# A change to a kernel

A Trainium2 kernel in Tile. Each change is traced through the code before it is run; then its result is given, and at the end why.

## The inputs

From the reference program:

~~~python
D_MODEL = 1024
BATCH = 1
SEQ = 1024
DEPTH = 1
CHUNK = 64
D_MIX = D_MODEL
D_MLSTM = D_MIX // 2
D_POOL = D_MIX - D_MLSTM
N_MLSTM_HEADS = 4
HEAD_DIM = D_MLSTM // N_MLSTM_HEADS
POOL_WINDOWS = (2, 4, 8, 16)
N_POOL_GROUPS = len(POOL_WINDOWS)
POOL_GROUP_DIM = D_POOL // N_POOL_GROUPS
CONV_WIDTH = 4
D_FF = 4 * D_MODEL
OFF_Q = 0
OFF_K = OFF_Q + D_MLSTM
OFF_V = OFF_K + D_MLSTM
OFF_G = OFF_V + D_MLSTM
OFF_O = OFF_G + 2 * N_MLSTM_HEADS
OFF_P = OFF_O + D_MLSTM
D_IN = OFF_P + D_POOL
ALPHA = (2.0 * DEPTH) ** 0.25
BETA = (8.0 * DEPTH) ** -0.25
LN_EPS = 1e-5
kernel_name = "hymba_mlstm_multiscale_pool_deepnorm"
_first_inputs = setup_inputs
_narrow_inputs = setup_inputs
~~~

The reference program's inputs, by name, type and shape:

~~~text
x: float32 [1, 1024, 1024]
w_in: float32 [1, 1024, 2568]
b_gate: float32 [1, 8]
w_conv: float32 [1, 4, 1024]
hn_g: float32 [1, 512]
w_pool: float32 [1, 4, 128, 128]
pool_scale: float32 [1, 512]
w_out: float32 [1, 1024, 1024]
ln1_g: float32 [1, 1024]
ln1_b: float32 [1, 1024]
w_ff1: float32 [1, 1024, 4096]
w_ff2: float32 [1, 4096, 1024]
ln2_g: float32 [1, 1024]
ln2_b: float32 [1, 1024]
~~~

## The kernel

This version passes the check below.

~~~python
import math
from contextlib import ExitStack
import concourse.bass as bass
import concourse.tile as tile
from concourse import mybir
from concourse._compat import with_exitstack
from concourse.masks import make_identity
F32 = mybir.dt.float32
F32R = mybir.dt.float32r
I32 = mybir.dt.int32
AF = mybir.ActivationFunctionType
ALU = mybir.AluOpType
P = 128
ALPHA = 2.0 ** 0.25
EPS = 1e-5
NEG = -1.0e30
@with_exitstack
def trunk_layer(ctx: ExitStack, tc: tile.TileContext, x, w_in, b_gate, w_conv, hn_g,
                w_pool, pool_scale, w_out, ln1_g, ln1_b, w_ff1, w_ff2, ln2_g, ln2_b, out):
    nc = tc.nc
    pe, act, dve, pool, sp = nc.tensor, nc.scalar, nc.vector, nc.gpsimd, nc.sync
    x, out = x[0], out[0]
    w_in, b_gate, w_conv, hn_g = w_in[0], b_gate[0:1], w_conv[0], hn_g[0:1]
    w_pool, pool_scale, w_out = w_pool[0], pool_scale[0], w_out[0]
    w_ff1, w_ff2 = w_ff1[0], w_ff2[0]
    S, D = x.shape
    DFF = w_ff1.shape[1]
    KB = D // P
    NH = 4
    HT = 512
    TT = HT // P
    OQ, OK, OV, OO, OP = 0, 512, 1024, 1544, 2056
    const = ctx.enter_context(tc.tile_pool(name="const", bufs=1))
    bigp = ctx.enter_context(tc.tile_pool(name="bigp", bufs=64))
    wp = ctx.enter_context(tc.tile_pool(name="wp", bufs=12))
    rawp = ctx.enter_context(tc.tile_pool(name="rawp", bufs=5))
    small = ctx.enter_context(tc.tile_pool(name="small", bufs=2))
    ps_mm = ctx.enter_context(tc.tile_pool(name="ps_mm", bufs=4, space=bass.MemoryType.PSUM))
    ps_ml = ctx.enter_context(tc.tile_pool(name="ps_ml", bufs=2, space=bass.MemoryType.PSUM))
    ps_tr = ctx.enter_context(tc.tile_pool(name="ps_tr", bufs=2, space=bass.MemoryType.PSUM))
    dram = ctx.enter_context(tc.tile_pool(name="dram", bufs=2, space=bass.MemoryType.DRAM))
    cnt = [0]
    anchor = [None]
    def nm(s):
        cnt[0] += 1
        return f"{s}_{cnt[0]}"
    def big(shape, dt=F32, name="b"):
        return bigp.tile(shape, dt, tag="big", name=nm(name))
    def sml(shape, tag, bufs=2):
        return small.tile(shape, F32, tag=tag, name=nm(tag), bufs=bufs)
    def mmps(shape):
        return ps_mm.tile(shape, F32, tag="mm", name=nm("mm"))
    def mlps(shape):
        return ps_ml.tile(shape, F32, tag="ml", name=nm("ml"))
    def trps(shape):
        return ps_tr.tile(shape, F32, tag="tr", name=nm("tr"))
    def split(hi, lo, src):
        act.copy(hi, src)
        dve.tensor_tensor(lo, src, hi.bitcast(F32), ALU.subtract)
    def after(ins, anchor):
        tc.add_manual_dep(
            ins.ins, anchor.ins.name,
            mybir.DependencyInfo(mybir.DependencyClass.NoSync, mybir.DependencyReason.DATA),
            reason="start of the load")
    def wpiece(src, n, before=None):
        raw = rawp.tile([P, 2, n], F32, tag="raw", name=nm("raw"))
        sp.dma_start(raw, src)
        if before is not None:
            before()
        hi = wp.tile([P, 2, n], F32R, tag="w", name=nm("whi"))
        lo = wp.tile([P, 2, n], F32R, tag="w", name=nm("wlo"))
        split(hi, lo, raw)
        return hi, lo
    def wcols(w, c0, n, lo=0, hi=KB // 2, split_after=None):
        ps = []
        for i in range(lo, hi):
            src = w[2 * i * P:2 * (i + 1) * P, c0:c0 + n].rearrange("(two p) c -> p two c", p=P)
            ps.append(wpiece(src, n, split_after))
        return ps
    def mm3(ps, lh, ll, rh, rl, start, stop):
        pe.matmul(ps, lhsT=lh, rhs=rh, start=start, stop=False)
        pe.matmul(ps, lhsT=lh, rhs=rl, start=False, stop=False)
        return pe.matmul(ps, lhsT=ll, rhs=rh, start=False, stop=stop)
    clock = [0]
    tasks = []
    def later(lag, fn):
        tasks.append((clock[0] + lag, len(tasks), fn))
    def tick(n=1):
        for _ in range(n):
            clock[0] += 1
            while True:
                due = [t for t in tasks if t is not None and t[0] <= clock[0]]
                if not due:
                    break
                t = min(due)
                tasks[t[1]] = None
                t[2]()
    ident = const.tile([P, P], F32, name="ident")
    make_identity(nc, ident)
    ones = const.tile([1, P], F32, name="ones")
    pool.memset(ones, 1.0)
    zcol = const.tile([16, 1], F32, name="zcol")
    pool.memset(zcol, 0.0)
    tri = big([P, P], name="tri")
    pool.memset(tri, 1.0)
    pool.affine_select(out=tri, in_=tri, pattern=[[1, P]], compare_op=ALU.is_ge, fill=0.0,
                       base=0, channel_multiplier=-1)
    mask = big([P, P], name="mask")
    pool.memset(mask, 0.0)
    pool.affine_select(out=mask, in_=mask, pattern=[[1, P]], compare_op=ALU.is_ge, fill=NEG,
                       base=0, channel_multiplier=-1)
    rcnt = const.tile([P, 16], F32, name="rcnt")
    for t in range(16):
        pool.memset(rcnt[:, t:t + 1], 1.0 / (t + 1))
    xraw = {}
    def load_x(jp, hc):
        raw = rawp.tile([P, 2, 512], F32, tag="raw", name=nm("xraw"))
        sp.dma_start(raw, x[2 * jp * P:(2 * jp + 2) * P, hc * 512:(hc + 1) * 512]
                     .rearrange("(two p) c -> p two c", p=P))
        xraw[jp, hc] = raw
    xT = {}
    def xT_alloc(hf):
        for kb in range(KB):
            xT[hf, kb] = (big([P, HT], F32R, "xTh"), big([P, HT], F32R, "xTl"))
    def x_transpose(hf, j, hc):
        raw = xraw[hf * 2 + j, hc]
        for kp in range(2 * hc, 2 * hc + 2):
            ps = trps([P, 2, 2, P])
            for a in range(2):
                kc = (2 * kp + a) % 4
                for b in range(2):
                    pe.transpose(ps[:, a, b, :], raw[:, b, kc * P:(kc + 1) * P], ident)
            for a in range(2):
                hi, lo = xT[hf, 2 * kp + a]
                split(hi[:, 2 * j * P:(2 * j + 2) * P], lo[:, 2 * j * P:(2 * j + 2) * P],
                      ps[:, a].rearrange("p b t -> p (b t)"))
    xT_alloc(0)
    load_x(0, 0)
    with tc.manual_schedule(engines={mybir.EngineType.Activation, mybir.EngineType.DVE}):
        w_first = wcols(w_in, OO, 512, 0, 1, split_after=lambda: x_transpose(0, 0, 0))
        load_x(0, 1)
        w_first += wcols(w_in, OO, 512, 1, 2, split_after=lambda: x_transpose(0, 0, 1))
    w_first += wcols(w_in, OO, 512, 2, 4)
    bg = const.tile([P, 8], F32, name="bg")
    pool.dma_start(bg, b_gate.to_broadcast([P, 8]))
    hng = big([P, 512], name="hng")
    pool.dma_start(hng, hn_g.to_broadcast([P, 512]))
    prow = big([36, P], name="prow")
    pool.dma_start(prow[0:32, :], w_conv.rearrange("j (b p) -> (j b) p", p=P))
    pool.dma_start(prow[32:36, :], pool_scale.rearrange("(b p) -> b p", p=P))
    ps = trps([P, 36])
    pe.transpose(ps, prow, ident[:36, :36])
    pcol = const.tile([P, 36], F32, name="pcol")
    dve.tensor_copy(pcol, ps)
    wpl = big([P, 4, P], name="wpl")
    pool.dma_start(wpl, w_pool.rearrange("g c d -> c g d"))
    wph, wpll = big([P, 4, P], F32R, "wph"), big([P, 4, P], F32R, "wpll")
    split(wph, wpll, wpl)
    qkc = const.tile([P, 8, 3], F32, name="qkc")
    pc = const.tile([P, 4, 15], F32, name="pc")
    pool.memset(qkc, 0.0)
    pool.memset(pc, 0.0)
    mst = const.tile([1, 4], F32, name="mst")
    pool.memset(mst, 0.0)
    og, v1, qT, kT, gt, yTp, yTm = {}, {}, {}, {}, {}, {}, {}
    def o_evac(c, ps):
        og[c] = big([P, 512], name="og")
        src = ps
        if c >= TT:
            act.copy(og[c], ps)
            src = og[c]
        def gate():
            act.activation(og[c], src, AF.Sigmoid)
            pool.tensor_tensor(og[c], og[c], hng, ALU.mult)
        if c < TT:
            gate()
        else:
            later(6, gate)
    def proj_o(hf):
        w = w_first if hf == 0 else wcols(w_in, OO, 512)
        for jp in range(TT // 2):
            js = (2 * jp, 2 * jp + 1)
            if hf == 0 and jp == 1:
                for hc in range(2):
                    load_x(1, hc)
                    x_transpose(0, 1, hc)
            pss = [mmps([P, 512]) for _ in js]
            for kb in range(KB):
                wh, wl = w[kb // 2]
                for j, ps in zip(js, pss):
                    s = slice(j * P, (j + 1) * P)
                    mm3(ps, xT[hf, kb][0][:, s], xT[hf, kb][1][:, s],
                        wh[:, kb % 2, :], wl[:, kb % 2, :], kb == 0, kb == KB - 1)
                if kb == 3:
                    tick()
            for j, ps in zip(js, pss):
                o_evac(hf * TT + j, ps)
            tick()
    def proj_vg(hf):
        w = wcols(w_in, OV, 520)
        gt[hf] = sml([P, TT, 8], "gt")
        for j in range(TT):
            c = hf * TT + j
            s = slice(j * P, (j + 1) * P)
            v1[c] = big([P, 4, 129], name="v1")
            pool.memset(v1[c][:, :, 128:129], 1.0)
            parts = ((0, 256), (256, 264))
            pss = [mmps([P, 264]) for _ in parts]
            for kb in range(KB):
                wh, wl = w[kb // 2]
                for ps, (c0, n) in zip(pss, parts):
                    mm3(ps[:, :n], xT[hf, kb][0][:, s], xT[hf, kb][1][:, s],
                        wh[:, kb % 2, c0:c0 + n], wl[:, kb % 2, c0:c0 + n], kb == 0, kb == KB - 1)
            for part, ps in enumerate(pss):
                act.copy(v1[c][:, 2 * part:2 * part + 2, 0:128],
                         ps[:, 0:256].rearrange("p (h d) -> p h d", d=P))
            dve.tensor_tensor(gt[hf][:, j, :], pss[1][:, 256:264], bg, ALU.add)
            tick()
    def chan_mm(hf, w, cbs):
        pss = [mmps([P, HT]) for _ in cbs]
        for kb in range(KB):
            wh, wl = w[kb // 2]
            for cb, ps in zip(cbs, pss):
                s = slice(cb * P, (cb + 1) * P)
                anchor[0] = mm3(ps, wh[:, kb % 2, s], wl[:, kb % 2, s], xT[hf, kb][0], xT[hf, kb][1],
                                kb == 0, kb == KB - 1)
            if kb == 3:
                tick()
        return pss
    def proj_qk(hf, which, w=None):
        w = w or wcols(w_in, (OQ, OK)[which], 512)
        dst = (qT, kT)[which]
        for j in range(TT):
            dst[hf * TT + j] = big([P, 4, P], name="qk")
        for cp in (0, 2):
            for cb, ps in zip((cp, cp + 1), chan_mm(hf, w, (cp, cp + 1))):
                b = 4 * which + cb
                u = big([P, HT + 3], name="u")
                dve.tensor_copy(u[:, 0:3], qkc[:, b, :])
                act.copy(u[:, 3:], ps)
                if hf == 0:
                    dve.tensor_copy(qkc[:, b, :], u[:, HT:HT + 3])
                a = big([P, HT], name="cv")
                dve.tensor_scalar(a, u[:, 0:HT], pcol[:, b:b + 1], None, op0=ALU.mult)
                for j in range(1, 4):
                    dve.scalar_tensor_tensor(a, u[:, j:j + HT], pcol[:, 8 * j + b:8 * j + b + 1], a,
                                             op0=ALU.mult, op1=ALU.add)
                for j in range(TT):
                    act.activation(dst[hf * TT + j][:, cb, :], a[:, j * P:(j + 1) * P], AF.Silu)
            tick()
        return w
    def pool_mean(hf, g, ps):
        win = 2 << g
        u = big([P, HT + 15], name="pu")
        pool.tensor_copy(u[:, 0:15], pc[:, g, :])
        act.copy(u[:, 15:], ps)
        if hf == 0:
            pool.tensor_copy(pc[:, g, :], u[:, HT:HT + 15])
        sa = big([P, HT + 15], name="ps")
        dve.tensor_tensor(sa[:, 1:], u[:, 1:], u[:, :HT + 14], ALU.add)
        step = 2
        while step < win:
            sb = big([P, HT + 15], name="ps")
            lo = 2 * step - 1
            dve.tensor_tensor(sb[:, lo:], sa[:, lo:], sa[:, lo - step:HT + 15 - step], ALU.add)
            sa = sb
            step *= 2
        if hf == 0:
            tmp = sml([P, 16], "ptmp", 1)
            pool.tensor_tensor(tmp[:, :win], sa[:, 15:15 + win], rcnt[:, :win], ALU.mult)
            pool.tensor_tensor(tmp[:, :win], tmp[:, :win], u[:, 15:15 + win], ALU.subtract)
        d = sa[:, 15:]
        dve.scalar_tensor_tensor(d, d, 1.0 / win, u[:, 15:], op0=ALU.mult, op1=ALU.subtract)
        if hf == 0:
            pool.tensor_copy(d[:, :win], tmp[:, :win])
        dh, dl = big([P, HT], F32R, "dh"), big([P, HT], F32R, "dl")
        dve.tensor_copy(dh, d)
        dve.tensor_tensor(dl, d, dh.bitcast(F32), ALU.subtract)
        return dh, dl
    def pool_map(hf, g, dh, dl):
        yp = mlps([P, HT])
        mm3(yp, wph[:, g, :], wpll[:, g, :], dh, dl, True, True)
        sc = pcol[:, 32 + g:33 + g]
        yh, yl = big([P, HT], F32R, "yph"), big([P, HT], F32R, "ypl")
        act.activation(yh, yp, AF.Copy, scale=sc)
        dve.scalar_tensor_tensor(yl, yp, sc, yh.bitcast(F32), op0=ALU.mult, op1=ALU.subtract)
        yTp[hf, g] = (yh, yl)
    def proj_p(hf):
        w = wcols(w_in, OP, 512)
        for gp in (0, 2):
            for g, ps in zip((gp, gp + 1), chan_mm(hf, w, (gp, gp + 1))):
                d = pool_mean(hf, g, ps)
                later(4, lambda g=g, d=d: pool_map(hf, g, *d))
            tick()
    G = {}
    def gates_stages(hf):
        g8 = gt[hf]
        iv, fv = g8[:, :, 0:4], g8[:, :, 4:8]
        v3 = lambda t: t.rearrange("p (c h) -> p c h", h=4)
        af, u, lnu, t1 = (sml([P, 16], n) for n in ("g_af", "g_u", "g_ln", "g_t1"))
        lf = sml([P, 16], "g_lf")
        ab = sml([P, 2, 16], "g_ab")
        dve.scalar_tensor_tensor(v3(af), fv, -1.0, fv, op0=ALU.mult, op1=ALU.min)
        act.activation(af, af, AF.Exp)
        dve.tensor_scalar(u, af, 1.0, None, op0=ALU.add)
        act.activation(lnu, u, AF.Ln)
        dve.scalar_tensor_tensor(t1, u, -1.0, af, op0=ALU.add, op1=ALU.subtract)
        dve.reciprocal(u, u)
        dve.tensor_tensor(t1, t1, u, ALU.mult)
        dve.tensor_tensor(t1, lnu, t1, ALU.subtract)
        dve.scalar_tensor_tensor(v3(lf), fv, 0.0, v3(t1), op0=ALU.min, op1=ALU.subtract)
        yield
        pa = trps([P, 16])
        pe.matmul(pa, lhsT=tri, rhs=lf, start=True, stop=True)
        dve.tensor_copy(ab[:, 0, :], pa)
        dve.tensor_tensor(v3(ab[:, 1, :]), iv, v3(ab[:, 0, :]), ALU.subtract)
        yield
        pt = trps([16, 2, P])
        for i in range(2):
            pe.transpose(pt[:, i, :], ab[:, i, :], ident)
        abT = big([16, 2, P], name="g_abT")
        dve.tensor_copy(abT, pt)
        cm = big([16, P], name="g_cm")
        dve.tensor_tensor_scan(cm, zcol.to_broadcast([16, P]), abT[:, 1, :], -3.0e38, op0=ALU.add, op1=ALU.max)
        yield
        pr = trps([1, 2, 16])
        pe.transpose(pr[:, 0, :], abT[:, 0, P - 1:P], ident[:16, :16])
        pe.transpose(pr[:, 1, :], cm[:, P - 1:P], ident[:16, :16])
        row = sml([1, 2, 16], "g_row")
        dve.tensor_copy(row, pr)
        dve.tensor_tensor(row[:, 1, :], row[:, 1, :], row[:, 0, :], ALU.add)
        m = sml([1, 20], "g_m")
        gm = sml([1, 16], "g_gm")
        dve.tensor_copy(m[:, 0:4], mst)
        for c in range(TT):
            s, s2 = slice(4 * c, 4 * c + 4), slice(4 * c + 4, 4 * c + 8)
            dve.tensor_tensor(gm[:, s], row[:, 0, s], m[:, s], ALU.add)
            dve.tensor_tensor(m[:, s2], gm[:, s], row[:, 1, s], ALU.max)
        dve.tensor_copy(mst, m[:, 16:20])
        rr = sml([1, 2, 16], "g_rr")
        dve.tensor_tensor(rr[:, 0, :], row[:, 0, :], m[:, 4:20], ALU.subtract)
        dve.tensor_tensor(rr[:, 1, :], gm, m[:, 4:20], ALU.subtract)
        yield
        pb = trps([P, 2, 16])
        pe.matmul(pb.rearrange("p a b -> p (a b)"), lhsT=ones, rhs=rr.rearrange("p a b -> p (a b)"),
                  start=True, stop=True)
        so, ep = sml([P, 16], "g_so"), sml([P, 16], "g_ep")
        act.activation(so, pb[:, 1, :], AF.Exp)
        dve.tensor_tensor(ep, ab[:, 1, :], pb[:, 0, :], ALU.add)
        act.activation(ep, ep, AF.Exp)
        pm = trps([16, 1])
        pe.transpose(pm, m[:, 0:16], ident[:1, :1])
        mp = sml([16, 1], "g_mp")
        dve.tensor_copy(mp, pm)
        gs = big([16, 2, P], name="g_gs")
        dve.tensor_scalar(gs[:, 0, :], cm, mp, -1.0, op0=ALU.max, op1=ALU.mult)
        act.activation(gs[:, 1, :], gs[:, 0, :], AF.Exp, bias=mp)
        th = big([16, P], name="g_th")
        dve.scalar_tensor_tensor(th, gs[:, 0, :], 0.5 * math.log(P), abT[:, 0, :],
                                 op0=ALU.add, op1=ALU.subtract)
        act.activation(th, th, AF.Exp)
        yield
        pth = trps([P, 16])
        pe.transpose(pth, th, ident[:16, :16])
        thr = sml([P, 16], "g_thr")
        dve.tensor_copy(thr, pth)
        dr = dram.tile([2, 16, P], F32, tag="bounce", name=nm("bounce"))
        act.dma_start(dr.rearrange("a r t -> r a t"), gs)
        G[hf] = dict(so=so, ep=ep, b=ab, thr=thr, dr=dr)
    def gates(hf):
        st = gates_stages(hf)
        for lag in (0, 2, 3, 5, 6, 8):
            later(lag, lambda: next(st, None))
    def rsqrt_eps(v, n):
        w, y, t = (sml([P, n], f"r{n}_{i}") for i in "wyt")
        dve.tensor_scalar(w, v, EPS, None, op0=ALU.add)
        dve.tensor_scalar(y.bitcast(I32), w.bitcast(I32), 1, None, op0=ALU.logical_shift_right)
        dve.tensor_scalar(y.bitcast(I32), y.bitcast(I32), -1, 0x5F3759DF, op0=ALU.mult, op1=ALU.add)
        dve.tensor_scalar(w, w, -0.5, None, op0=ALU.mult)
        for _ in range(3):
            if n == 1:
                dve.scalar_tensor_tensor(t, y, y, w, op0=ALU.mult, op1=ALU.mult)
            else:
                dve.tensor_tensor(t, y, y, ALU.mult)
                dve.tensor_tensor(t, t, w, ALU.mult)
            dve.scalar_tensor_tensor(y, t, 1.5, y, op0=ALU.add, op1=ALU.mult)
        return y
    C = big([P, 4, 129], name="C")
    def mlstm_stages(c):
        hf, j = divmod(c, TT)
        g = G[hf]
        last = c == S // P - 1
        ng = big([P, 4, P], name="ng")
        si = big([P, 4, P], name="si") if c else None
        for i, t in ((0, ng), (1, si))[:2 if c else 1]:
            src = g["dr"][i, 4 * j:4 * j + 4, :]
            sp.dma_start(t.rearrange("p h t -> p (h t)"),
                         src.rearrange("h t -> (h t)").unsqueeze(0).to_broadcast([P, 512]))
        pool.tensor_tensor(ng, ng, mask.unsqueeze(1).to_broadcast([P, 4, P]), ALU.add)
        for h in range(4):
            act.activation(ng[:, h, :], ng[:, h, :], AF.Exp, bias=g["b"][:, 1, 4 * j + h:4 * j + h + 1])
        yield
        q, k, v = qT[c], kT[c], v1[c]
        ps = mlps([P, 4, P])
        for h in range(4):
            pe.matmul(ps[:, h, :], lhsT=k[:, h, :], rhs=q[:, h, :], start=True, stop=True)
        dve.tensor_tensor(ng, ng, ps, ALU.mult)
        if c:
            pool.tensor_tensor(si, si, q, ALU.mult)
        if not last:
            pk = trps([P, 4, P])
            for h in range(4):
                pe.transpose(pk[:, h, :], k[:, h, :], ident)
            kt = big([P, 4, P], name="kt")
            act.copy(kt, pk)
            vs = big([P, 4, 129], name="vs")
            pool.tensor_tensor(vs, v, g["ep"][:, 4 * j:4 * j + 4].unsqueeze(2).to_broadcast([P, 4, 129]),
                               ALU.mult)
        yield
        o = big([P, 4, 129], name="o")
        for hp in range(2):
            po = mlps([P, 2, 129])
            for i in range(2):
                h = 2 * hp + i
                if c:
                    pe.matmul(po[:, i, :], lhsT=si[:, h, :], rhs=C[:, h, :], start=True, stop=False)
                pe.matmul(po[:, i, :], lhsT=ng[:, h, :], rhs=v[:, h, :], start=(c == 0), stop=True)
            act.copy(o[:, 2 * hp:2 * hp + 2, :], po)
        if not last:
            for hp in range(2):
                pcl = mlps([P, 2, 129])
                for i in range(2):
                    h = 2 * hp + i
                    pe.matmul(pcl[:, i, :], lhsT=kt[:, h, :], rhs=vs[:, h, :], start=True, stop=True)
                if c == 0:
                    dve.tensor_copy(C[:, 2 * hp:2 * hp + 2, :], pcl)
                else:
                    for i in range(2):
                        h = 2 * hp + i
                        dve.scalar_tensor_tensor(C[:, h, :], C[:, h, :],
                                                 g["so"][:, 4 * j + h:4 * j + h + 1], pcl[:, i, :],
                                                 op0=ALU.mult, op1=ALU.add)
        r, st, mv, w = sml([P, 4], "n_r"), sml([P, 4, 6], "n_st"), sml([P, 4, 2], "n_mv"), sml([P, 4], "n_w")
        den = o[:, :, 128]
        dve.scalar_tensor_tensor(r, den, -1.0, den, op0=ALU.mult, op1=ALU.max)
        dve.tensor_tensor(r, r, g["thr"][:, 4 * j:4 * j + 4], ALU.max)
        dve.reciprocal(r, r)
        for h in range(4):
            dve.bn_stats(st[:, h, :], o[:, h, 0:128])
            dve.bn_aggr(mv[:, h, :], st[:, h, :])
        dve.tensor_tensor(w, mv[:, :, 1], r, ALU.mult)
        dve.tensor_tensor(w, w, r, ALU.mult)
        w = rsqrt_eps(w, 4)
        dve.tensor_tensor(w, w, r, ALU.mult)
        y = big([P, 4, P], name="y")
        for h in range(4):
            dve.tensor_scalar(y[:, h, :], o[:, h, 0:128], mv[:, h, 0:1], w[:, h:h + 1],
                              op0=ALU.subtract, op1=ALU.mult)
        dve.tensor_tensor(y.rearrange("p h d -> p (h d)"), y.rearrange("p h d -> p (h d)"), og[c], ALU.mult)
        yield
        pt = trps([P, 4, P])
        for h in range(4):
            pe.transpose(pt[:, h, :], y[:, h, :], ident)
        yh, yl = big([P, 4, P], F32R, "ymh"), big([P, 4, P], F32R, "yml")
        split(yh, yl, pt)
        yTm[c] = (yh, yl)
    def mlstm(hf):
        for i in range(TT):
            st = mlstm_stages(hf * TT + i)
            for lag in (max(2 * i - 2, 0), 2 * i + (i == 0), 2 * i + 2, 2 * i + 4):
                later(lag, lambda st=st: next(st, None))
    def layer_norm(z, gb, bb, spread=0, parts=2):
        cuts = [(0, 0), (0, 256), (1, 0), (1, 256)] if parts == 4 else [(0, 0), (1, 0)]
        n = 1024 // parts
        st, mv = sml([P, parts, 6], f"l_st{parts}"), sml([P, 2], "l_mv")
        for i, (e, o) in enumerate(cuts):
            dve.bn_stats(st[:, i, :], z[e][:, o:o + n])
        dve.bn_aggr(mv, st)
        if spread == "late":
            neg = sml([P, 1], "l_neg")
            dve.tensor_scalar(neg, mv[:, 0:1], -1.0, None, op0=ALU.mult)
            act.activation(z[1], z[1], AF.Identity, bias=neg)
            pool.tensor_tensor(z[1], z[1], gb[1], ALU.mult)
            r = rsqrt_eps(mv[:, 1:2], 1)
            dve.scalar_tensor_tensor(z[0], z[0], mv[:, 0:1], gb[0], op0=ALU.subtract, op1=ALU.mult)
            for e in range(2):
                dve.scalar_tensor_tensor(z[e], z[e], r, bb[e], op0=ALU.mult, op1=ALU.add)
            return
        r = rsqrt_eps(mv[:, 1:2], 1)
        es = {0: (), 1: (1,), 2: (0, 1)}[spread]
        if es:
            shift = sml([P, 1], "l_sh")
            dve.scalar_tensor_tensor(shift, mv[:, 0:1], -1.0, r, op0=ALU.mult, op1=ALU.mult)
        for e in range(2):
            if e in es:
                act.activation(z[e], z[e], AF.Identity, scale=r, bias=shift)
                pool.tensor_tensor(z[e], z[e], gb[e], ALU.mult)
                pool.tensor_tensor(z[e], z[e], bb[e], ALU.add)
            else:
                dve.scalar_tensor_tensor(z[e], z[e], mv[:, 0:1], gb[e], op0=ALU.subtract, op1=ALU.mult)
                dve.scalar_tensor_tensor(z[e], z[e], r, bb[e], op0=ALU.mult, op1=ALU.add)
    def load_gb(g, b, anchor):
        res = []
        for v in (g, b):
            ts = []
            for e in range(2):
                t = big([P, 512], name="lngb")
                after(pool.dma_start(t, v[0:1, e * 512:(e + 1) * 512].to_broadcast([P, 512])), anchor)
                ts.append(t)
            res.append(ts)
        return res
    z = {}
    def out_proj(e, gb):
        w = wcols(w_out, e * 512, 512)
        for cp in range(0, S // P, 2):
            xr = rawp.tile([P, 2, 512], F32, tag="raw", name=nm("xres"))
            sp.dma_start(xr, x[cp * P:(cp + 2) * P, e * 512:(e + 1) * 512].rearrange("(two p) c -> p two c", p=P))
            pss = [mmps([P, 512]) for _ in range(2)]
            for n, kb in enumerate((4, 5, 6, 7, 0, 1, 2, 3)):
                wh, wl = w[kb // 2]
                for c, ps in zip((cp, cp + 1), pss):
                    hf, j = divmod(c, TT)
                    if kb >= 4:
                        lh, ll = (t[:, j * P:(j + 1) * P] for t in yTp[hf, kb - 4])
                    else:
                        lh, ll = (t[:, kb, :] for t in yTm[c])
                    mm3(ps, lh, ll, wh[:, kb % 2, :], wl[:, kb % 2, :], n == 0, n == KB - 1)
                if n == 3:
                    tick()
            for c, ps in zip((cp, cp + 1), pss):
                z[c, e] = big([P, 512], name="z")
                dve.scalar_tensor_tensor(z[c, e], xr[:, c % 2, :], ALPHA, ps, op0=ALU.mult, op1=ALU.add)
                if e == 1:
                    layer_norm([z[c, 0], z[c, 1]], *gb, spread=1 if c < 6 else 0)
            if e == 1 and cp % TT == 2:
                x1_later(cp // TT)
            tick()
    xT2 = {}
    def x1_transpose(hf, kbs):
        for kb in kbs:
            hi, lo = big([P, HT], F32R, "x1h"), big([P, HT], F32R, "x1l")
            ps = trps([P, TT, P])
            for j in range(TT):
                pe.transpose(ps[:, j, :], z[hf * TT + j, kb // 4][:, (kb % 4) * P:(kb % 4 + 1) * P], ident)
            split(hi, lo, ps.rearrange("p j t -> p (j t)"))
            xT2[hf, kb] = (hi, lo)
    def x_second(j):
        for hc in range(2):
            load_x(2 + j, hc)
        if j == 0:
            xT_alloc(1)
        later(1, lambda: x_transpose(1, j, 0))
        later(1, lambda: x_transpose(1, j, 1))
    def x1_later(hf):
        for i, lag in enumerate((3, 4, 4, 4) if hf == 0 else (2, 3, 3, 4)):
            later(lag, lambda i=i: x1_transpose(hf, (2 * i, 2 * i + 1)))
    proj_o(0)
    proj_p(0)
    proj_vg(0)
    gates(0)
    later(3, lambda: x_second(0))
    later(5, lambda: x_second(1))
    proj_qk(0, 0)
    w_k = proj_qk(0, 1)
    proj_qk(1, 1, w_k)
    later(1, lambda: mlstm(0))
    proj_vg(1)
    gates(1)
    proj_o(1)
    proj_qk(1, 0)
    later(1, lambda: mlstm(1))
    proj_p(1)
    gb1 = load_gb(ln1_g, ln1_b, anchor[0])
    out_proj(0, gb1)
    out_proj(1, gb1)
    NF = DFF // 512
    for n in range(NF):
        w1 = wcols(w_ff1, n * 512, 512)
        hT = {}
        for hf in range(2):
            for fb in range(4):
                ps = mmps([P, HT])
                s = slice(fb * P, (fb + 1) * P)
                for kb in range(KB):
                    wh, wl = w1[kb // 2]
                    first = mm3(ps, wh[:, kb % 2, s], wl[:, kb % 2, s], xT2[hf, kb][0], xT2[hf, kb][1],
                                kb == 0, kb == KB - 1)
                tick()
                r = big([P, HT], name="r")
                act.activation(r, ps, AF.Relu)
                dve.tensor_tensor(r, r, r, ALU.mult)
                hh, hl = big([P, HT], F32R, "hh"), big([P, HT], F32R, "hl")
                split(hh, hl, r)
                hT[hf, fb] = (hh, hl)
        if n == NF - 1:
            gb2 = load_gb(ln2_g, ln2_b, first)
        w2 = []
        for fb in range(4):
            r0 = n * 512 + fb * P
            w2.append(wpiece(w_ff2[r0:r0 + P, :].rearrange("p (two c) -> p two c", two=2), 512))
        for c in range(S // P):
            hf, j = divmod(c, TT)
            s = slice(j * P, (j + 1) * P)
            last = n == NF - 1 and c == S // P - 1
            for e, o, m in ((0, 0, 512), (1, 0, 256), (1, 256, 256)) if last else ((0, 0, 512), (1, 0, 512)):
                ps = mmps([P, m])
                for fb in range(4):
                    hh, hl = hT[hf, fb]
                    mm3(ps, hh[:, s], hl[:, s], w2[fb][0][:, e, o:o + m], w2[fb][1][:, e, o:o + m],
                        fb == 0, fb == 3)
                zs = z[c, e][:, o:o + m]
                if n == 0:
                    dve.scalar_tensor_tensor(zs, zs, ALPHA, ps, op0=ALU.mult, op1=ALU.add)
                else:
                    dve.tensor_tensor(zs, zs, ps, ALU.add)
            if n == NF - 1:
                layer_norm([z[c, 0], z[c, 1]], *gb2, spread="late" if last else 1 if c == 6 else 2, parts=4 if last else 2)
                for e in range(2):
                    sp.dma_start(out[c * P:(c + 1) * P, e * 512:(e + 1) * 512], z[c, e])
_INS = ["x", "w_in", "b_gate", "w_conv", "hn_g", "w_pool", "pool_scale", "w_out",
        "ln1_g", "ln1_b", "w_ff1", "w_ff2", "ln2_g", "ln2_b"]
def kernel(**inputs):
    import numpy as _np
    import concourse.bacc as _bacc
    from concourse.bass_utils import run_bass_kernel_spmd as _run
    nc = _bacc.Bacc("TRN2", target_bir_lowering=False, num_devices=1)
    arrays, args = {}, []
    for name in _INS:
        a = _np.ascontiguousarray(inputs[name])
        arrays[f"in_{name}_dram"] = a
        args.append(nc.dram_tensor(f"in_{name}_dram", a.shape, mybir.dt.from_np(a.dtype),
                                   kind="ExternalInput").ap())
    shape = tuple(inputs["x"].shape)
    args.append(nc.dram_tensor("out_0_dram", shape, F32, kind="ExternalOutput").ap())
    with tile.TileContext(nc) as tc:
        trunk_layer(tc, *args)
    r = _run(nc, [arrays], core_ids=[0])
    return r.results[0]["out_0_dram"]
~~~

## The check

Each version is built for the chip and then run in the instruction-level simulator with its race detector on. The run must end, and the outputs must be finite and agree with the reference within bounds. A version can fail by a data race, a semaphore race, a deadlock, NaN or inf, wrong values, a read of memory that it has not written, or a refusal by the build. The simulator fills memory that was never written with NaN and refuses most reads of bytes that still belong to an earlier tile. Tile gives a tile its slot at its first write; tiles of one tag take their slots in the order in which the code first writes them, while other ready work may be reordered; a deadlock over slots is found when the kernel is built.

## Change 1, to the kernel above

~~~diff
--- before.py
+++ after.py
@@ -31,14 +31,16 @@
     TT = HT // P
     OQ, OK, OV, OO, OP = 0, 512, 1024, 1544, 2056
     const = ctx.enter_context(tc.tile_pool(name="const", bufs=1))
-    bigp = ctx.enter_context(tc.tile_pool(name="bigp", bufs=64))
-    wp = ctx.enter_context(tc.tile_pool(name="wp", bufs=12))
-    rawp = ctx.enter_context(tc.tile_pool(name="rawp", bufs=5))
+    wp = ctx.enter_context(tc.tile_pool(name="wp", bufs=15))
+    rawp = ctx.enter_context(tc.tile_pool(name="rawp", bufs=10))
+    zp = ctx.enter_context(tc.tile_pool(name="zp", bufs=8))
     small = ctx.enter_context(tc.tile_pool(name="small", bufs=2))
     ps_mm = ctx.enter_context(tc.tile_pool(name="ps_mm", bufs=4, space=bass.MemoryType.PSUM))
     ps_ml = ctx.enter_context(tc.tile_pool(name="ps_ml", bufs=2, space=bass.MemoryType.PSUM))
     ps_tr = ctx.enter_context(tc.tile_pool(name="ps_tr", bufs=2, space=bass.MemoryType.PSUM))
     dram = ctx.enter_context(tc.tile_pool(name="dram", bufs=2, space=bass.MemoryType.DRAM))
+    early = ExitStack()
+    bigp = early.enter_context(tc.tile_pool(name="bigp", bufs=33))
     cnt = [0]
     anchor = [None]
     def nm(s):
@@ -121,7 +123,13 @@
     xT = {}
     def xT_alloc(hf):
         for kb in range(KB):
-            xT[hf, kb] = (big([P, HT], F32R, "xTh"), big([P, HT], F32R, "xTl"))
+            if hf == 0:
+                t = zp.tile([P, 2, HT], F32R, tag="z", name=nm("xT"))
+            elif kb < 5:
+                t = rawp.tile([P, 2, HT], F32R, tag="raw", name=nm("xT"))
+            else:
+                t = wp.tile([P, 2, HT], F32R, tag="w", name=nm("xT"))
+            xT[hf, kb] = (t[:, 0, :], t[:, 1, :])
     def x_transpose(hf, j, hc):
         raw = xraw[hf * 2 + j, hc]
         for kp in range(2 * hc, 2 * hc + 2):
@@ -528,22 +536,26 @@
                 if n == 3:
                     tick()
             for c, ps in zip((cp, cp + 1), pss):
-                z[c, e] = big([P, 512], name="z")
+                if e == 0:
+                    t = zp.tile([P, 2, 512], F32, tag="z", name=nm("z"))
+                    for i in range(2):
+                        z[c, i] = t[:, i, :]
                 dve.scalar_tensor_tensor(z[c, e], xr[:, c % 2, :], ALPHA, ps, op0=ALU.mult, op1=ALU.add)
                 if e == 1:
                     layer_norm([z[c, 0], z[c, 1]], *gb, spread=1 if c < 6 else 0)
             if e == 1 and cp % TT == 2:
                 x1_later(cp // TT)
             tick()
-    xT2 = {}
-    def x1_transpose(hf, kbs):
+    xq = {}
+    def x1_transpose(hf, kbs, alloc):
         for kb in kbs:
-            hi, lo = big([P, HT], F32R, "x1h"), big([P, HT], F32R, "x1l")
+            if kb % 2 == 0:
+                xq[kb // 4, hf, kb % 4 // 2] = alloc()
+            t = xq[kb // 4, hf, kb % 4 // 2]
             ps = trps([P, TT, P])
             for j in range(TT):
                 pe.transpose(ps[:, j, :], z[hf * TT + j, kb // 4][:, (kb % 4) * P:(kb % 4 + 1) * P], ident)
-            split(hi, lo, ps.rearrange("p j t -> p (j t)"))
-            xT2[hf, kb] = (hi, lo)
+            act.copy(t[:, kb % 2, :], ps.rearrange("p j t -> p (j t)"))
     def x_second(j):
         for hc in range(2):
             load_x(2 + j, hc)
@@ -551,9 +563,12 @@
             xT_alloc(1)
         later(1, lambda: x_transpose(1, j, 0))
         later(1, lambda: x_transpose(1, j, 1))
+    def rawt(name):
+        return rawp.tile([P, 2, 512], F32, tag="raw", name=nm(name))
     def x1_later(hf):
-        for i, lag in enumerate((3, 4, 4, 4) if hf == 0 else (2, 3, 3, 4)):
-            later(lag, lambda i=i: x1_transpose(hf, (2 * i, 2 * i + 1)))
+        if hf == 0:
+            for i, lag in enumerate((3, 4, 4, 4)):
+                later(lag, lambda i=i: x1_transpose(0, (2 * i, 2 * i + 1), lambda: rawt("x1")))
     proj_o(0)
     proj_p(0)
     proj_vg(0)
@@ -573,50 +588,211 @@
     gb1 = load_gb(ln1_g, ln1_b, anchor[0])
     out_proj(0, gb1)
     out_proj(1, gb1)
-    NF = DFF // 512
-    for n in range(NF):
-        w1 = wcols(w_ff1, n * 512, 512)
-        hT = {}
-        for hf in range(2):
-            for fb in range(4):
-                ps = mmps([P, HT])
-                s = slice(fb * P, (fb + 1) * P)
-                for kb in range(KB):
-                    wh, wl = w1[kb // 2]
-                    first = mm3(ps, wh[:, kb % 2, s], wl[:, kb % 2, s], xT2[hf, kb][0], xT2[hf, kb][1],
-                                kb == 0, kb == KB - 1)
-                tick()
-                r = big([P, HT], name="r")
-                act.activation(r, ps, AF.Relu)
-                dve.tensor_tensor(r, r, r, ALU.mult)
-                hh, hl = big([P, HT], F32R, "hh"), big([P, HT], F32R, "hl")
-                split(hh, hl, r)
-                hT[hf, fb] = (hh, hl)
-        if n == NF - 1:
-            gb2 = load_gb(ln2_g, ln2_b, first)
-        w2 = []
-        for fb in range(4):
-            r0 = n * 512 + fb * P
-            w2.append(wpiece(w_ff2[r0:r0 + P, :].rearrange("p (two c) -> p two c", two=2), 512))
-        for c in range(S // P):
-            hf, j = divmod(c, TT)
-            s = slice(j * P, (j + 1) * P)
-            last = n == NF - 1 and c == S // P - 1
-            for e, o, m in ((0, 0, 512), (1, 0, 256), (1, 256, 256)) if last else ((0, 0, 512), (1, 0, 512)):
-                ps = mmps([P, m])
-                for fb in range(4):
-                    hh, hl = hT[hf, fb]
-                    mm3(ps, hh[:, s], hl[:, s], w2[fb][0][:, e, o:o + m], w2[fb][1][:, e, o:o + m],
-                        fb == 0, fb == 3)
-                zs = z[c, e][:, o:o + m]
-                if n == 0:
-                    dve.scalar_tensor_tensor(zs, zs, ALPHA, ps, op0=ALU.mult, op1=ALU.add)
+    early.close()
+    fq = ctx.enter_context(tc.tile_pool(name="fq", bufs=16, reuse_waits="tile"))
+    def quad(name="q"):
+        return fq.tile([P, 2, 512], F32, tag="q", name=nm(name))
+    def opnd(t):
+        hi = wp.tile([P, 2, 512], F32R, tag="w", name=nm("oh"))
+        lo = wp.tile([P, 2, 512], F32R, tag="w", name=nm("ol"))
+        split(hi, lo, t)
+        return hi, lo
+    x1_transpose(1, range(KB), lambda: quad("x1"))
+    NR = DFF // 1024
+    C2 = range(2)
+    banks = [lambda: mmps([P, 512]), None]
+    flip = [0]
+    def aux():
+        flip[0] ^= 1
+        return (mlps, trps)[flip[0]]([P, 512])
+    banks[1] = aux
+    def left_sums(A):
+        for p in C2:
+            A["s1", p] = A["new"]()
+            pool.tensor_tensor(A["s1", p], A[1, 0, p], A[1, 1, p], ALU.add)
+            pool.tensor_tensor(A[1, 0, p], A[0, 0, p], A[1, 0, p], ALU.subtract)
+            pool.tensor_tensor(A[0, 0, p], A["s1", p], A[0, 0, p], ALU.subtract)
+    def left(A, i):
+        if i == 6:
+            left_sums(A)
+        src = {1: (0, 0), 2: (0, 1), 6: (0, 0), 5: ("s1",), 7: (1, 0), 3: (0, 1), 4: (1, 1)}[i]
+        return [opnd(A[(*src, p)]) for p in C2]
+    def left_late(A):
+        for p in C2:
+            pool.tensor_tensor(A[0, 1, p], A[0, 1, p], A[0, 0, p], ALU.subtract)
+    def right_sums(B):
+        for p in C2:
+            B["t1", p] = B["new"]()
+            dve_or = B["eng"]
+            dve_or.tensor_tensor(B["t1", p], B[0, 1, p], B[0, 0, p], ALU.subtract)
+            dve_or.tensor_tensor(B[0, 0, p], B[1, 1, p], B["t1", p], ALU.subtract)
+            pool.tensor_tensor(B[0, 1, p], B[1, 1, p], B[0, 1, p], ALU.subtract)
+    def right_late(B):
+        for p in C2:
+            pool.tensor_tensor(B[1, 0, p], B[1, 0, p], B[0, 0, p], ALU.subtract)
+    RSRC = {1: (0, 0), 2: (1, 0), 6: (0, 0), 5: ("t1",), 7: (0, 1), 3: (1, 1), 4: (1, 0)}
+    ORDER = (1, 2, 6, 5, 7, 3, 4)
+    def right(B, i):
+        if i == 6:
+            right_sums(B)
+        return [opnd(B[(*RSRC[i], p)]) for p in C2]
+    xs = {}
+    def x_right(r, B, i):
+        if r == 0:
+            if i == 6:
+                right_sums(B)
+            res = []
+            for p in C2:
+                t = B[(*RSRC[i], p)]
+                res.append(opnd(t))
+                d = dram.tile([P, 2, 512], F32, tag=f"xs{i}{p}", name=nm("xs"), bufs=1)
+                pool.dma_start(d, t)
+                xs[i, p] = d
+            return res
+        res = []
+        for p in C2:
+            t = quad("xs")
+            sp.dma_start(t, xs[i, p])
+            res.append(opnd(t))
+        return res
+    def load_w1(r):
+        A = {"new": lambda: rawt("s1")}
+        for f, k in ((0, 0), (0, 1), (1, 0), (1, 1)):
+            for p in C2:
+                A[f, k, p] = rawt("w1")
+                sp.dma_start(A[f, k, p], w_ff1[k * 512 + p * 256:k * 512 + (p + 1) * 256,
+                                               r * 1024 + f * 512:r * 1024 + (f + 1) * 512]
+                             .rearrange("(two p) c -> p two c", p=P))
+        return A
+    def load_w2(r):
+        B = {"new": lambda: rawt("t1"), "eng": pool}
+        for f, d in ((0, 0), (1, 0), (0, 1), (1, 1)):
+            for p in C2:
+                B[f, d, p] = rawt("w2")
+                r0 = r * 1024 + f * 512 + p * 256
+                sp.dma_start(B[f, d, p], w_ff2[r0:r0 + 256, d * 512:(d + 1) * 512]
+                             .rearrange("(two p) c -> p two c", p=P))
+        return B
+    def product(L, R, ps, first, last, outer="k"):
+        steps = [(p, kk) for p in C2 for kk in C2]
+        its = [(s, m) for s in steps for m in range(4)] if outer == "k" else \
+            [(s, m) for m in range(4) for s in steps]
+        for (p, kk), m in its:
+            s = slice(m * P, (m + 1) * P)
+            anchor[0] = mm3(ps[m], L[p][0][:, kk, s], L[p][1][:, kk, s], R[p][0][:, kk, :], R[p][1][:, kk, :],
+                first and p == 0 and kk == 0, last and p == 1 and kk == 1)
+    CHAIN = {1: (0, True, False), 6: (0, False, False), 7: (0, False, False), 4: (0, False, True),
+             2: (1, True, True), 5: (1, True, False), 3: (1, False, True)}
+    jobs = []
+    for r in range(NR):
+        for ph in range(2):
+            for i in ORDER:
+                jobs.append((r, ph, i))
+    state = {}
+    H = {}
+    def hpiece(key):
+        H[key] = quad("h")
+        return H[key]
+    def square(t):
+        dve.scalar_tensor_tensor(t, t, 0.0, t, op0=ALU.max, op1=ALU.mult)
+    def prep(n):
+        r, ph, i = jobs[n]
+        if ph == 0:
+            if i == 1:
+                state["A"] = load_w1(r)
+                if r == 0:
+                    B = {"new": lambda: quad("xt"), "eng": dve}
+                    for (k, t, p), q in xq.items():
+                        B[k, t, p] = q
+                    state["B"] = B
                 else:
-                    dve.tensor_tensor(zs, zs, ps, ALU.add)
-            if n == NF - 1:
-                layer_norm([z[c, 0], z[c, 1]], *gb2, spread="late" if last else 1 if c == 6 else 2, parts=4 if last else 2)
-                for e in range(2):
-                    sp.dma_start(out[c * P:(c + 1) * P, e * 512:(e + 1) * 512], z[c, e])
+                    state["B"] = None
+            A, B = state["A"], state["B"]
+            R = x_right(r, B, i)
+            L = left(A, i)
+            if i == 6:
+                left_late(A)
+                if r == 0:
+                    right_late(B)
+        else:
+            if i == 1:
+                state["B"] = load_w2(r)
+                A = {"new": lambda: quad("hs")}
+                state["A"] = A
+                for t in C2:
+                    for f in C2:
+                        for p in C2:
+                            A[t, f, p] = None
+            A, B = state["A"], state["B"]
+            for t in C2:
+                for f in C2:
+                    for p in C2:
+                        if A[t, f, p] is None and (f, t, p) in H:
+                            A[t, f, p] = H.pop((f, t, p))
+            R = right(B, i)
+            L = left(A, i)
+            if i == 6:
+                right_late(B)
+                left_late(A)
+        return L, R
+    held = {}
+    def evict1(i, ps, r):
+        for m in range(4):
+            p, mm = divmod(m, 2)
+            if i in (1, 6, 5):
+                key = {1: (0, 0), 6: (0, 1), 5: (1, 1)}[i]
+                if mm == 0:
+                    hpiece((*key, p))
+                act.copy(H[(*key, p)][:, mm, :], ps[m])
+            elif i in (2, 7, 3):
+                t = H[(*{2: (0, 0), 7: (1, 1), 3: (0, 1)}[i], p)]
+                dve.tensor_tensor(t[:, mm, :], t[:, mm, :], ps[m], ALU.add)
+                if mm:
+                    square(t)
+            else:
+                if mm == 0:
+                    hpiece((1, 0, p))
+                t = H[1, 0, p]
+                act.activation(t[:, mm, :], ps[m], AF.Relu)
+                if mm:
+                    dve.tensor_tensor(t, t, t, ALU.mult)
+    def evict2(i, ps, r):
+        outs = {1: (0, 0), 2: (0, 0), 6: (0, 1), 5: (1, 1), 7: (1, 1), 3: (0, 1), 4: (1, 0)}
+        t, d = outs[i]
+        for j in range(4):
+            c = t * 4 + j
+            zs = z[c, d]
+            if r == 0 and i in (1, 6, 5, 4):
+                dve.scalar_tensor_tensor(zs, zs, ALPHA, ps[j], op0=ALU.mult, op1=ALU.add)
+            else:
+                dve.tensor_tensor(zs, zs, ps[j], ALU.add)
+            if r == NR - 1 and i in (3, 4):
+                finish(c)
+    gb2 = []
+    def finish(c):
+        layer_norm([z[c, 0], z[c, 1]], *gb2, spread="late" if c == 7 else 0 if c > 4 else 2)
+        for e in range(2):
+            sp.dma_start(out[c * P:(c + 1) * P, e * 512:(e + 1) * 512], z[c, e])
+    ready = prep(0)
+    open_ps = {}
+    for n, (r, ph, i) in enumerate(jobs):
+        L, R = ready
+        if n + 1 < len(jobs):
+            ready = prep(n + 1)
+        which, first, last = CHAIN[i]
+        if first:
+            open_ps[which] = [banks[which ^ ph]() for _ in range(4)]
+        ps = open_ps[which]
+        if (r, ph, i) == (NR - 1, 1, 5):
+            for v in (ln2_g, ln2_b):
+                t = quad("lngb")
+                for e in C2:
+                    after(pool.dma_start(t[:, e, :], v[0:1, e * 512:(e + 1) * 512].to_broadcast([P, 512])),
+                          anchor[0])
+                gb2.append([t[:, e, :] for e in C2])
+        fin = r == NR - 1 and ph == 1 and i in (3, 4)
+        product(L, R, ps, first, last, "m" if fin else "k")
+        (evict1, evict2)[ph](i, ps, r)
 _INS = ["x", "w_in", "b_gate", "w_conv", "hn_g", "w_pool", "pool_scale", "w_out",
         "ln1_g", "ln1_b", "w_ff1", "w_ff2", "ln2_g", "ln2_b"]
 def kernel(**inputs):
~~~

### Trace

1. Hunks in order.
- Pools: `wp` 12→15, `rawp` 5→10, new `zp` of 8 (4096-byte tiles), `bigp` 64→33 in its own `early` stack.
- `xT_alloc`: half 0 in `zp`; half 1 in `rawp` (kb 0-4) and `wp` (kb 5-7).
- `out_proj`: `z` pairs in `zp`.
- `x1_transpose`: unsplit F32 pairs in `xq`, half 0 from tag "raw", half 1 from `fq`.
- `x1_later`: half 0 only.
- FFN: seven-product scheme in four rounds of two phases, `fq` of 16 over the closed `bigp`, operands split into tag "w", PSUM groups over "mm" or "ml"/"tr", and DRAM tiles `xs`.

2. Does SBUF still fit? The widest "big" tile is `HT + 15` = 527 floats, 2108 bytes.
- Before, with the "w" and "raw" slots at 4160 bytes ([P, 2, 520] in `proj_vg`): 64·2108 + 12·4160 + 5·4160 = 134912 + 49920 + 20800 = 205632.
- After: 33·2108 + (15+10)·4160 + 8·4096 = 69564 + 104000 + 32768 = 206332, which is 700 more.
- The `l_st4` tag (96 bytes × 2 = 192) disappears, since no call passes `parts=4`. With tile sizes rounded to 32 bytes the growth is 576, or 384 net of that 192.
- `const` is about 1.7 KB and `small` about 3.6 KB, giving near 211.7 KB against roughly 208 KiB = 212992 usable, by the Trainium skill's SBUF page. `fq` needs 65536, inside the 69564 freed. Space closes.

3. Are transposes left pending, now that the FFN has no `tick()`? `x1_later(0)` runs at e=1, cp=2, clock T. Later ticks: end of cp=2 (T+1), cp=4 (T+2, T+3), cp=6 (T+4, T+5). Lags 3, 4, 4, 4 all fire inside `out_proj(1)`. Half 1 is called directly. Nothing is left over.

4. Is `zp` free for `z`? `xT[0, kb]` takes all 8 slots and is last read in `proj_qk(0, 1)`, while `z[0, 0]` first appears in `out_proj(0)`. `proj_qk(1, 1, w_k)` reads half 1. Eight `z` pairs then fill the 8 slots. No conflict.

5. Do 33 "big" slots carry the trunk? Which tiles live into `out_proj`?
- `yTp[hf, g] = (yh, yl)`: 2 halves × 4 groups × 2 = 16 tiles, each from `big`. Both `out_proj(0, gb1)` and `out_proj(1, gb1)` read them.
- `yTm[c] = (yh, yl)`: 8 × 2 = 16, also read by both calls.
- `load_gb`: 4 `lngb` tiles, written in code before `out_proj(0)` and read by the layer norms at e == 1.
The sum is 36 against 33, so some early ones must die before the last are written. Whether that is possible depends on ordering.

6. Timing of `mlstm(1)`. It is queued with `later(1, ...)` at clock T', so its base is T'+1. `proj_p(1)` makes 4 ticks, and `out_proj(0)` two per cp.
- Fourth stages, by lag `2 * i + 4`: `yTm[4]` at T'+5, `yTm[5]` at T'+7 (cp=2, n==3), `yTm[6]` at T'+9, `yTm[7]` at T'+11.
- Third stages: chunk 6 at T'+7, with a later task index than chunk 5's fourth stage; chunk 7 at T'+9. So `y` of chunks 6 and 7 comes after `yTm[5]` in the tag's order.

7. Live "big" tiles when the pair `yTm[5]` must be first written:
- `yTp`: 16.
- `yTm[0..4]`: 10, total 26.
- `lngb`: 4, total 30.
- `C`, read by chunk 7's third stage (`rhs=C[:, h, :]`): 31.
- `v1[6]`, `v1[7]`, read by third stages whose `o` tiles come later in the tag: 33.
- `og[6]`, `og[7]`, multiplied into `y` tiles that also come later: 35.
The pair itself makes 37, and `si`, `ng` of chunks 6 and 7 add more. Only 33 slots exist.

8. Can reordered work free any of them early? Only `out_proj(1)` drops `yTp` and `yTm[0..3]`. Its PSUM comes from tag "mm", 4 slots, in code order after those of `out_proj(0)`.
- The cp=4 and cp=6 pairs of e=0 must be first written before any e=1 pair, and together they hold all 4 slots.
- For e=1, cp=0 to get a slot, the tile of one of chunks 4 to 7 must finish. Each reads, beside its own `yTm` pair, `yTp[1, 2]` and `yTp[1, 3]`, whose `pool_map` falls on the tick of `yTm[5]` with a later task index.
- All four thus need something after `yTm[5]` in the "big" order.
The `lngb` tiles wait for e=1 too; `C`, `v1`, `og` wait for `o` and `y` tiles behind `yTm[5]`. The circle is closed: `yTm[5]` waits for a slot, the slot for e=1 or chunks 6 and 7, and those for `yTm[5]`. No scheduling choice among ready instructions opens it.

9. Remaining places: tag "raw" in the first FFN round. Half 0 of `xq` holds 4 of 10 slots: `B[0,0,p]` and `B[1,0,p]`. `load_w1(0)` writes 8 `w1` tiles, and `left_sums` then 2 `s1` tiles.
- `B[0,0,p]` can die after `right_late`, which has no dependence on `A` and may move ahead. That leaves `B[1,0,0..1]` plus eight `A` = 10 when `s1` needs its slot.
- All eight `A` tiles are needed in `left_sums` or later. `B[1,0,p]` is read again for i=4 by `opnd`, whose "w" tiles follow those of i=6's left operand, which needs `s1`.
So a second slot cycle stands here, independent of the first.

10. Tag "w": each `prep` splits 8 tiles, and two preps make 16 against 15. Product n needs only its own 8 and frees some before the sixteenth, so the limit delays without blocking.

11. PSUM groups: two chains of 4 banks. In phase 0 chain 0 has the "mm" banks and chain 1 "ml"/"tr", by `banks[which ^ ph]`; each [P, 512] F32 tile fills one 2 KiB bank, so no two open groups share a zero region. Phase 1 exchanges them. Engines reading PSUM are `act` and `dve`; `pool` touches no PSUM tile, as the Trainium skill's PSUM page requires.

12. Ranking. The "big" cycle of steps 5-8 is met first and holds on every order the code permits; the "raw" cycle of step 9 would stop the build even without it. Both are waits for slots, so the forecast is a deadlock found when the kernel is built. The unprinted meaning of `reuse_waits="tile"` affects only `fq` and does not bear on either.

Verdict before the run: it deadlocks (chance of passing: 9 in 100).

### Result

The version deadlocked.

~~~text
DeadlockException: Deadlock detected!
Tile whi_304_1884 (needed by I-1886, InstTensorCopy from kernel.py::60) is waiting for a slot of tag 'w' of pool 'wp' (bufs=15); all of that tag's slots are held by whi_247_1514, whi_250_1520, whi_253_1526, whi_256_1532, whi_298_1872, whi_301_1878, wlo_248_1515, wlo_251_1521, wlo_254_1527, wlo_257_1533, wlo_299_1873, wlo_302_1879, xT_170_1007, xT_171_1008, xT_172_1009.
Tile raw_378_2231 (needed by I-2232, InstDMACopy from kernel.py::69) is waiting for a slot of tag 'raw' of pool 'rawp' (bufs=10); all of that tag's slots are held by raw_303_1882, raw_306_1888, raw_369_2213, raw_372_2219, raw_375_2225, xT_165_1002, xT_166_1003, xT_167_1004, xT_168_1005, xT_169_1006.
Tile mm_295_1817 (needed by I-1819, InstMatmult from kernel.py::83) is waiting for a slot of tag 'mm' of pool 'ps_mm' (bufs=4); all of that tag's slots are held by mm_266_1610, mm_267_1611, mm_273_1680, mm_274_1681.
Tile si_264_1600 (needed by I-1602, InstDMACopy from kernel.py::405) is waiting for a slot of tag 'big' of pool 'bigp' (bufs=33); all of that tag's slots are held by hng_29_195, mask_2_96, ng_263_1599, og_38_267, og_39_270, og_48_363, og_49_366, qk_142_867, qk_143_868, qk_144_869, qk_194_1121, qk_195_1122, qk_196_1123, qk_230_1360, qk_231_1361, qk_232_1362, qk_233_1363, tri_1_93, v1_105_590, v1_114_661, v1_117_716, v1_126_787, v1_259_1537, wph_33_206, wpll_34_207, yph_109_649, yph_112_657, yph_121_775, yph_124_783, ypl_110_650, ypl_113_658, ypl_122_776, ypl_125_784.
If the tiles on a line above must be live at the same time, raise bufs= for their tag or give some of them another tag.
  line 811, in kernel: with tile.TileContext(nc) as tc:
~~~

## Trying a fix

The "big" line stops at si_264, chunk 1 of mlstm(0), well before the yTm[5] of step 7. Its 33 holders are hng, mask, tri, wph, wpll, 4 og, 10 qk, 5 v1, 8 half-0 yTp tiles and ng_263. The remaining chunks still need them, and those chunks' tiles queue behind si_264. The "w", "raw" and "mm" lines are likely followers. `bufs=33` sets it off: `zp` idles between the two uses of its slots while xT(1) fills "raw" and "w". A recount of the trunk in code order reaches 47 once load_gb comes after out_proj(0). So xT(1) should follow xT(0) in `zp`, and the trunk's "w" and "raw" should close with `bigp`. That also mends step 9: all x1 pairs go to "q", leaving ten FFN "raw" slots.

~~~diff
--- before.py
+++ after.py
@@ -32,6 +32,4 @@
     OQ, OK, OV, OO, OP = 0, 512, 1024, 1544, 2056
     const = ctx.enter_context(tc.tile_pool(name="const", bufs=1))
-    wp = ctx.enter_context(tc.tile_pool(name="wp", bufs=15))
-    rawp = ctx.enter_context(tc.tile_pool(name="rawp", bufs=10))
     zp = ctx.enter_context(tc.tile_pool(name="zp", bufs=8))
     small = ctx.enter_context(tc.tile_pool(name="small", bufs=2))
@@ -41,5 +39,7 @@
     dram = ctx.enter_context(tc.tile_pool(name="dram", bufs=2, space=bass.MemoryType.DRAM))
     early = ExitStack()
-    bigp = early.enter_context(tc.tile_pool(name="bigp", bufs=33))
+    bigp = early.enter_context(tc.tile_pool(name="bigp", bufs=48))
+    wp = early.enter_context(tc.tile_pool(name="wp", bufs=12))
+    rawp = early.enter_context(tc.tile_pool(name="rawp", bufs=5))
     cnt = [0]
     anchor = [None]
@@ -124,10 +124,5 @@
     def xT_alloc(hf):
         for kb in range(KB):
-            if hf == 0:
-                t = zp.tile([P, 2, HT], F32R, tag="z", name=nm("xT"))
-            elif kb < 5:
-                t = rawp.tile([P, 2, HT], F32R, tag="raw", name=nm("xT"))
-            else:
-                t = wp.tile([P, 2, HT], F32R, tag="w", name=nm("xT"))
+            t = zp.tile([P, 2, HT], F32R, tag="z", name=nm("xT"))
             xT[hf, kb] = (t[:, 0, :], t[:, 1, :])
     def x_transpose(hf, j, hc):
@@ -544,6 +539,4 @@
                 if e == 1:
                     layer_norm([z[c, 0], z[c, 1]], *gb, spread=1 if c < 6 else 0)
-            if e == 1 and cp % TT == 2:
-                x1_later(cp // TT)
             tick()
     xq = {}
@@ -562,20 +555,16 @@
         if j == 0:
             xT_alloc(1)
-        later(1, lambda: x_transpose(1, j, 0))
-        later(1, lambda: x_transpose(1, j, 1))
+        x_transpose(1, j, 0)
+        x_transpose(1, j, 1)
     def rawt(name):
-        return rawp.tile([P, 2, 512], F32, tag="raw", name=nm(name))
-    def x1_later(hf):
-        if hf == 0:
-            for i, lag in enumerate((3, 4, 4, 4)):
-                later(lag, lambda i=i: x1_transpose(0, (2 * i, 2 * i + 1), lambda: rawt("x1")))
+        return fq.tile([P, 2, 512], F32, tag="raw", name=nm(name), bufs=10)
     proj_o(0)
     proj_p(0)
     proj_vg(0)
     gates(0)
-    later(3, lambda: x_second(0))
-    later(5, lambda: x_second(1))
     proj_qk(0, 0)
     w_k = proj_qk(0, 1)
+    x_second(0)
+    x_second(1)
     proj_qk(1, 1, w_k)
     later(1, lambda: mlstm(0))
@@ -586,6 +575,6 @@
     later(1, lambda: mlstm(1))
     proj_p(1)
+    out_proj(0, None)
     gb1 = load_gb(ln1_g, ln1_b, anchor[0])
-    out_proj(0, gb1)
     out_proj(1, gb1)
     early.close()
@@ -594,9 +583,10 @@
         return fq.tile([P, 2, 512], F32, tag="q", name=nm(name))
     def opnd(t):
-        hi = wp.tile([P, 2, 512], F32R, tag="w", name=nm("oh"))
-        lo = wp.tile([P, 2, 512], F32R, tag="w", name=nm("ol"))
+        hi = fq.tile([P, 2, 512], F32R, tag="w", name=nm("oh"), bufs=15)
+        lo = fq.tile([P, 2, 512], F32R, tag="w", name=nm("ol"), bufs=15)
         split(hi, lo, t)
         return hi, lo
-    x1_transpose(1, range(KB), lambda: quad("x1"))
+    for hf in range(2):
+        x1_transpose(hf, range(KB), lambda: quad("x1"))
     NR = DFF // 1024
     C2 = range(2)
~~~

In code order the trunk needs at most 47 of 48 "big" slots. Early pools take 48·2112 + 17·4160 = 172096 bytes; the FFN's 41 tiles take 167936, inside that. The eight x1 pairs, t1 and six H tiles fill "q" to 16 before releases are needed. The main risk is `fq`, whose weight loads could now start over closed pools, and an FFN that has not yet run; the seven-product algebra and the bank exchange check out on paper. Chance of passing: 66 in 100.

The patched version stopped with an error in the simulator.

~~~text
RuntimeError: Attempt to read from psum tensor mm_722_3955 but that data is in the middle of an accumulation group. 
~~~

### A second try, on top of the first

The run shows the slot deadlock gone and another fault that it hid: the version built, and the simulator now refuses a read of mm_722. In `CHAIN`, chain 0 opens at product 1 and sets stop only at product 4, and chain 1 runs from 5 to 3 the same way. Yet `evict1` and `evict2` read after each product, so the reads after 1, 6, 7 and 5 fall inside an open group. The message names an "mm" tile, as chain 0 uses in phase 0. A repair can close a group before every read. An early stop followed by start=False would rest on unprinted simulator rules. Giving each product its own start and stop, with the shared sums carried in H and z, rests on none and mends both chains in both phases.

~~~diff
--- before.py
+++ after.py
@@ -672,6 +672,6 @@
             anchor[0] = mm3(ps[m], L[p][0][:, kk, s], L[p][1][:, kk, s], R[p][0][:, kk, :], R[p][1][:, kk, :],
                 first and p == 0 and kk == 0, last and p == 1 and kk == 1)
-    CHAIN = {1: (0, True, False), 6: (0, False, False), 7: (0, False, False), 4: (0, False, True),
-             2: (1, True, True), 5: (1, True, False), 3: (1, False, True)}
+    CHAIN = {1: (0, True, True), 6: (0, True, True), 7: (0, True, True), 4: (0, True, True),
+             2: (1, True, True), 5: (1, True, True), 3: (1, True, True)}
     jobs = []
     for r in range(NR):
@@ -730,31 +730,35 @@
         for m in range(4):
             p, mm = divmod(m, 2)
-            if i in (1, 6, 5):
-                key = {1: (0, 0), 6: (0, 1), 5: (1, 1)}[i]
-                if mm == 0:
-                    hpiece((*key, p))
-                act.copy(H[(*key, p)][:, mm, :], ps[m])
-            elif i in (2, 7, 3):
-                t = H[(*{2: (0, 0), 7: (1, 1), 3: (0, 1)}[i], p)]
+            if i == 1:
+                for k in C2:
+                    if mm == 0:
+                        hpiece((0, k, p))
+                    act.copy(H[0, k, p][:, mm, :], ps[m])
+                continue
+            if i == 5 and mm == 0:
+                act.copy(hpiece((1, 0, p)), H[1, 1, p])
+            if i == 4:
+                ts = [state["A"][0, 1, p]]
+            else:
+                keys = {2: ((0, 0),), 6: ((0, 1),), 5: ((0, 1), (1, 1)),
+                        7: ((1, 1), (1, 0)), 3: ((0, 1),)}[i]
+                ts = [H[(*key, p)] for key in keys]
+            for t in ts:
                 dve.tensor_tensor(t[:, mm, :], t[:, mm, :], ps[m], ALU.add)
-                if mm:
-                    square(t)
-            else:
-                if mm == 0:
-                    hpiece((1, 0, p))
-                t = H[1, 0, p]
-                act.activation(t[:, mm, :], ps[m], AF.Relu)
-                if mm:
-                    dve.tensor_tensor(t, t, t, ALU.mult)
+            if mm and i == 6:
+                act.copy(hpiece((1, 1, p)), ts[0])
+            if mm and i in (2, 7, 3, 4):
+                square(ts[0])
     def evict2(i, ps, r):
-        outs = {1: (0, 0), 2: (0, 0), 6: (0, 1), 5: (1, 1), 7: (1, 1), 3: (0, 1), 4: (1, 0)}
-        t, d = outs[i]
+        outs = {1: ((0, 0), (0, 1), (1, 1), (1, 0)), 2: ((0, 0),), 6: ((0, 1), (1, 1), (1, 0)),
+                5: ((0, 1), (1, 1)), 7: ((1, 1), (1, 0)), 3: ((0, 1),), 4: ((1, 0),)}
         for j in range(4):
-            c = t * 4 + j
-            zs = z[c, d]
-            if r == 0 and i in (1, 6, 5, 4):
-                dve.scalar_tensor_tensor(zs, zs, ALPHA, ps[j], op0=ALU.mult, op1=ALU.add)
-            else:
-                dve.tensor_tensor(zs, zs, ps[j], ALU.add)
+            for t, d in outs[i]:
+                c = t * 4 + j
+                zs = z[c, d]
+                if r == 0 and i == 1:
+                    dve.scalar_tensor_tensor(zs, zs, ALPHA, ps[j], op0=ALU.mult, op1=ALU.add)
+                else:
+                    dve.tensor_tensor(zs, zs, ps[j], ALU.add)
             if r == NR - 1 and i in (3, 4):
                 finish(c)
~~~

Every group now stops before its evacuation, and consecutive products alternate between the "mm" banks and the "ml"/"tr" banks. By hand the four outputs still receive the same products, and ALPHA scales each z once, at product 1. H[0, 1] comes earlier and H[1, 0] comes at product 5, when B[0, 0], t1 and B[0, 1] have given back slots, so 16 "q" slots hold. Still open: the numeric bounds and the race detector over the rest of the FFN. Chance of passing: 77 in 100.

The patched version passed the check.

The run bears out both patches together, in the simulator and not on a chip; no hunk ran alone. The patch cures both faults and keeps the seven products. It gives up PSUM sums shared between products, half 0's x1 transposes inside `out_proj(1)` and the loading of half 1's `xT` during the first `proj_qk` calls. In the first try, "The remaining chunks still need them" is too broad: `tri` is held for `gates(1)`, `hng` for the later gates of `o_evac`, `wph` and `wpll` for `pool_map` of half 1, and the `yTp` tiles for `out_proj`. All of these wait behind si_264 as well.

## Why change 1 failed

A slot of one tag frees only after its tile's last use, and, by the check, first writes keep code order. Before the change, 64 slots less half 1's 16 `xT` tiles left 48 in `mlstm(0)` for the trunk's other "big" tiles; the change leaves them 33. The rule behind the second fault is the simulator's: no read inside an open accumulation group. The old FFN read each bank after `stop`. The Trainium skill's PSUM page lets hardware do a synchronised mid-group read, so the second patch meets a rule of the check rather than a fault of the chip.

On a chip. The build stops while the instructions are being ordered, so no program exists and nothing reaches a chip.

The trace in hindsight. Right outcome and tag, wrong place: steps 5 to 8 put the cycle at `yTm[5]` in `out_proj`, and step 12's "met first" is false, since the build stops earlier, in `mlstm(0)`. No step counted the tiles alive there.

Step 7's "35" wrongly counts `v1[6]`: its last reader is a matmul into `mlps`, needing no "big" slot, so the list gives 34, and 36 with the pair. Chunk 6's `si` and `ng` can die with it. The 16 for `yTp` is wrong too: `pool_map` of half 1's groups 2 and 3 falls on the tick of `yTm[5]` with a later task index, so 12 are written by then, and the 4 `dh` and `dl` tiles of those groups live in place of the other 4. The list also leaves out `wph` and `wpll`, which `pool_map` of those groups still reads, and chunk 6's `kt` and `vs`, whose `pcl` tiles come behind chunk 6's `po` tiles in tag "ml". The sum still exceeds 33; not run.

Step 10 weighed tag "w" only in the FFN. Step 9's "raw" cycle recounts correctly (10 held, `s1` the eleventh) but was not run; the patched version puts all of `xq` in tag "q".

Step 11 checked that open groups share no zero region, but not whether a group is closed when `evict1` or `evict2` reads it. That fault showed only once the deadlock was gone.

To carry over. When a change alters a shared tag's `bufs` or its tiles, count the tag's live tiles at each stage where long-lived sets overlap, from the earliest on, and compare with the new `bufs`. A count above it is a deadlock where the last uses of the held tiles all wait for tiles that come later in the tag's order. Where PSUM sums span several products, check each read against the group's stop, as this simulator requires.
